# A change to a kernel

A Trainium2 kernel in Tile for eight cores. Each change is traced through the code before it is run; then its result is given, and at the end why.

## The reference

~~~python
import jax, jax.numpy as jnp
from jax import lax
import numpy as np
D_MODEL = 1024
BATCH = 1
SEQ = 512
DEPTH = 1
CHUNK = 64
Q_BLOCK = 2 * CHUNK
MIX_WIDTH = D_MODEL
POOL_WIDTH = MIX_WIDTH // 2
POOL_WINDOWS = (2, 4, 8, 16)
POOL_GROUP = POOL_WIDTH // len(POOL_WINDOWS)
ATTN_WIDTH = MIX_WIDTH - POOL_WIDTH
ATTN_HEADS = 8
HEAD_DIM = ATTN_WIDTH // ATTN_HEADS
IN_WIDTH = POOL_WIDTH + 3 * ATTN_WIDTH + ATTN_HEADS
PEER_HEADS = 8
PEER_KEYS = 128
PEER_EXPERTS = PEER_KEYS * PEER_KEYS
PEER_QUERY = 256
PEER_TOPK = 16
PEER_TOKEN_BLOCK = 128
EPS = 1e-6
kernel_name = "hybrid_pool_fox_peer_block"
def rms_norm(x, g):
    xf = x.astype(jnp.float32)
    y = xf * lax.rsqrt(jnp.mean(xf * xf, axis=-1, keepdims=True) + EPS)
    return (y * g.astype(jnp.float32)).astype(x.dtype)
def pool_mixer(p, w_pool, pool_scale):
    B, S, _ = p.shape
    pf = p.astype(jnp.float32)
    cs = jnp.cumsum(pf, axis=1)
    cs = jnp.concatenate([jnp.zeros_like(cs[:, :1]), cs], axis=1)
    t = jnp.arange(S)
    outs = []
    for gi, w in enumerate(POOL_WINDOWS):
        sl = slice(gi * POOL_GROUP, (gi + 1) * POOL_GROUP)
        start = jnp.maximum(t + 1 - w, 0)
        win_sum = cs[:, 1:, sl] - cs[:, start, sl]
        cnt = (t + 1 - start).astype(jnp.float32)[None, :, None]
        outs.append(win_sum / cnt - pf[:, :, sl])
    pooled = jnp.stack(outs, axis=2).astype(p.dtype)
    y = jnp.einsum('bsgc,gcd->bsgd', pooled, w_pool).reshape(B, S, POOL_WIDTH)
    return y * pool_scale
def forgetting_attention(q, k, v, log_f):
    B, S, H, Dh = q.shape
    F = jnp.cumsum(log_f, axis=1).transpose(0, 2, 1)
    scale = Dh ** -0.5
    outs = []
    for i in range(S // Q_BLOCK):
        q0 = i * Q_BLOCK
        kv_len = q0 + Q_BLOCK
        s = jnp.einsum('bqhd,bkhd->bhqk', q[:, q0:kv_len], k[:, :kv_len]).astype(jnp.float32) * scale
        s = s + F[:, :, q0:kv_len, None] - F[:, :, None, :kv_len]
        qpos = q0 + jnp.arange(Q_BLOCK)
        kpos = jnp.arange(kv_len)
        s = jnp.where(kpos[None, :] <= qpos[:, None], s, -jnp.inf)
        pr = jax.nn.softmax(s, axis=-1)
        outs.append(jnp.einsum('bhqk,bkhd->bqhd', pr.astype(v.dtype), v[:, :kv_len]))
    return jnp.concatenate(outs, axis=1)
def peer_ffn(h, w_query, sub_keys, expert_u, expert_v):
    B, S, D = h.shape
    T = B * S
    ht = h.reshape(T, D)
    q = (ht @ w_query).reshape(T, PEER_HEADS, 2, PEER_QUERY // 2)
    s1 = jnp.einsum('thc,kc->thk', q[:, :, 0], sub_keys[0]).astype(jnp.float32)
    s2 = jnp.einsum('thc,kc->thk', q[:, :, 1], sub_keys[1]).astype(jnp.float32)
    v1, i1 = lax.top_k(s1, PEER_TOPK)
    v2, i2 = lax.top_k(s2, PEER_TOPK)
    cand_s = (v1[..., :, None] + v2[..., None, :]).reshape(T, PEER_HEADS, PEER_TOPK * PEER_TOPK)
    cand_i = (i1[..., :, None] * PEER_KEYS + i2[..., None, :]).reshape(T, PEER_HEADS, PEER_TOPK * PEER_TOPK)
    top_s, top_pos = lax.top_k(cand_s, PEER_TOPK)
    expert_idx = jnp.take_along_axis(cand_i, top_pos, axis=-1)
    gates = jax.nn.softmax(top_s, axis=-1).astype(h.dtype)
    nb = T // PEER_TOKEN_BLOCK
    def block(args):
        xb, idx, g = args
        u = expert_u[idx]
        a = jax.nn.gelu(jnp.einsum('thkd,td->thk', u, xb), approximate=False)
        return jnp.einsum('thk,thkd->td', g * a, expert_v[idx])
    y = lax.map(block, (ht.reshape(nb, PEER_TOKEN_BLOCK, D),
                        expert_idx.reshape(nb, PEER_TOKEN_BLOCK, PEER_HEADS, PEER_TOPK),
                        gates.reshape(nb, PEER_TOKEN_BLOCK, PEER_HEADS, PEER_TOPK)))
    return y.reshape(B, S, D)
def setup_float32(seed: int = 0) -> dict:
    key = jax.random.key(0)
    ks = jax.random.split(key, 16)
    f32 = jnp.float32
    nrm = lambda k, shape, s: jax.random.normal(k, shape, f32) * s
    return {
        "x": jax.random.normal(ks[0], (BATCH, SEQ, D_MODEL), f32),
        "norm1_g": 1.0 + nrm(ks[1], (DEPTH, D_MODEL), 0.02),
        "w_in": nrm(ks[2], (DEPTH, D_MODEL, IN_WIDTH), D_MODEL ** -0.5),
        "b_forget": jax.random.uniform(ks[3], (DEPTH, ATTN_HEADS), f32, 1.0, 4.0),
        "q_norm_g": 1.0 + nrm(ks[4], (DEPTH, ATTN_HEADS, HEAD_DIM), 0.02),
        "k_norm_g": 1.0 + nrm(ks[5], (DEPTH, ATTN_HEADS, HEAD_DIM), 0.02),
        "w_pool": nrm(ks[6], (DEPTH, len(POOL_WINDOWS), POOL_GROUP, POOL_GROUP), POOL_GROUP ** -0.5),
        "pool_scale": 1.0 + nrm(ks[7], (DEPTH, POOL_WIDTH), 0.02),
        "w_out": nrm(ks[8], (DEPTH, MIX_WIDTH, D_MODEL), MIX_WIDTH ** -0.5),
        "norm2_g": 1.0 + nrm(ks[9], (DEPTH, D_MODEL), 0.02),
        "w_query": nrm(ks[10], (DEPTH, D_MODEL, PEER_HEADS * PEER_QUERY), D_MODEL ** -0.5),
        "peer_sub_keys": nrm(ks[11], (DEPTH, 2, PEER_KEYS, PEER_QUERY // 2), (PEER_QUERY // 2) ** -0.5),
        "expert_u": nrm(ks[12], (DEPTH, PEER_EXPERTS, D_MODEL), D_MODEL ** -0.5),
        "expert_v": nrm(ks[13], (DEPTH, PEER_EXPERTS, D_MODEL), PEER_HEADS ** -0.5),
    }
def reference_float32(x, norm1_g, w_in, b_forget, q_norm_g, k_norm_g, w_pool, pool_scale, w_out,
              norm2_g, w_query, peer_sub_keys, expert_u, expert_v):
    B, S, _ = x.shape
    for l in range(DEPTH):
        h = rms_norm(x, norm1_g[l])
        z = h @ w_in[l]
        o = POOL_WIDTH
        z_pool = z[..., :o]
        q = z[..., o:o + ATTN_WIDTH].reshape(B, S, ATTN_HEADS, HEAD_DIM)
        k = z[..., o + ATTN_WIDTH:o + 2 * ATTN_WIDTH].reshape(B, S, ATTN_HEADS, HEAD_DIM)
        v = z[..., o + 2 * ATTN_WIDTH:o + 3 * ATTN_WIDTH].reshape(B, S, ATTN_HEADS, HEAD_DIM)
        f_logit = z[..., o + 3 * ATTN_WIDTH:].astype(jnp.float32) + b_forget[l].astype(jnp.float32)
        log_f = jax.nn.log_sigmoid(f_logit)
        q = rms_norm(q, q_norm_g[l])
        k = rms_norm(k, k_norm_g[l])
        y_pool = pool_mixer(z_pool, w_pool[l], pool_scale[l])
        y_attn = forgetting_attention(q, k, v, log_f).reshape(B, S, ATTN_WIDTH)
        x = x + jnp.concatenate([y_pool, y_attn], axis=-1) @ w_out[l]
        x = x + peer_ffn(rms_norm(x, norm2_g[l]), w_query[l], peer_sub_keys[l], expert_u[l], expert_v[l])
    return x
_drawn_inputs = setup_float32
def setup_float32(seed=0):
    import zlib
    import numpy as np
    out = dict(_drawn_inputs(seed))
    spreads = {}
    factors = {'q_norm_g': 17.762, 'k_norm_g': 17.301, 'pool_scale': 8.341, 'norm2_g': 12.949}
    for name, (base, spread) in spreads.items():
        noise = np.random.default_rng([zlib.crc32(name.encode()), seed]).standard_normal(out[name].shape)
        drawn = base * np.exp(spread * noise) if base else spread * noise
        out[name] = __import__('jax').numpy.asarray(drawn.astype(out[name].dtype))
    for name, factor in factors.items():
        out[name] = (out[name] * factor).astype(out[name].dtype)
    return out
def setup_inputs():
    return {k: jnp.asarray(v).astype(jnp.bfloat16) for k, v in setup_float32(0).items()}
def reference(**inputs):
    out = reference_float32(**{k: v.astype(jnp.float32) for k, v in inputs.items()})
    return jax.tree.map(lambda v: v.astype(jnp.bfloat16), out)
~~~

## The kernel

This version passes the check below. Lines that stand in the diff are not repeated here, as marked.

~~~python
import numpy as np
import concourse.bass as bass
from concourse import mybir
from concourse.kernels.custom_comms.mesh import (
    tile_mesh_allgather_device,
    tile_mesh_alltoall_device,
)
BF = mybir.dt.bfloat16
F32 = mybir.dt.float32
U32 = mybir.dt.uint32
AF = mybir.ActivationFunctionType
OP = mybir.AluOpType
AX = mybir.AxisListType
ALL = ("core_a", "core_b", "hbm")
GROUPS = [list(range(8))]
EPS = 1e-6
NEG = -1e30
def input_shard_spec():
    return {
        "q_norm_g": (None, ALL, None),
        "k_norm_g": (None, ALL, None),
        "b_forget": (None, ALL),
        "w_pool": (None, ("core_a", "core_b"), None, "hbm"),
        "pool_scale": (None, ALL),
        "w_query": (None, None, ALL),
        "expert_u": (None, ALL, None),
        "expert_v": (None, ALL, None),
    }
def _bands():
    out = np.zeros((4, 128, 384), np.float32)
    s = np.arange(128)[:, None]
    t = np.arange(128)[None, :]
    for g, w in enumerate((2, 4, 8, 16)):
        inside = (s <= t) & (s > t - w)
        eye = (s == t).astype(np.float32)
        out[g, :, 0:128] = inside / np.float32(w) - eye
        out[g, :, 128:256] = inside / np.minimum(t + 1, w).astype(np.float32) - eye
        out[g, :, 256:384] = (s > t + 128 - w) / np.float32(w)
    return out
def kernel(tc, ins, outs):
    nc = tc.nc
    x, w_in = ins["x"][0], ins["w_in"][0]
    out = outs[0][0]
    band_dram = nc.inline_tensor(_bands(), name="bands_in")
    pid_s = nc.scalar.partition_id()
    with tc.sbuf_pool(name="keep", bufs=1) as keep:
# ... lines 47 to 53 stand in the diff
        wq = keep.tile([128, 8, 256], BF, name="wq")
        keysT = keep.tile([128, 2, 128], F32, name="keysT")
        h2own = keep.tile([128, 512], BF, name="h2own")
        h2all = keep.tile([128, 8, 512], BF, name="h2all")
        x2r = keep.tile([128, 4, 128], F32, name="x2r")
        io7 = keep.tile([128, 256], U32, name="io7")
        io8 = keep.tile([128, 256], U32, name="io8")
# ... lines 61 to 67 stand in the diff
            wvp = pa.tile([128, 8, 192], BF, name="wvp")
            wf = pa.tile([128, 8, 2], BF, name="wf")
            g1T = pa.tile([128, 8], BF, name="g1T")
            g1f = pa.tile([128, 8], F32, name="g1f")
            gq = pa.tile([64, 1], BF, name="gq")
            gk = pa.tile([64, 1], BF, name="gk")
            gqk = pa.tile([64, 1], F32, name="gqk")
            bfg = pa.tile([128, 1], BF, name="bfg")
            bff = pa.tile([128, 1], F32, name="bff")
            band = pa.tile([128, 384], F32, name="band")
            wp = pa.tile([128, 64], BF, name="wp")
            wpf = pa.tile([128, 64], F32, name="wpf")
            psc = pa.tile([128, 1], BF, name="psc")
# ... lines 81 to 87 stand in the diff
                )
            nc.gpsimd.dma_start(out=g1T[:], in_=ins["norm1_g"][0].rearrange("(k p) -> p k", p=128))
            wv = w_in.rearrange("(k p) c -> p k c", p=128)
            for c0, base in ((0, 512), (64, 1024)):
                nc.scalar.dma_start(
                    out=wi[:, :, c0 : c0 + 64], in_=wv[:, :, bass.ds(pid_s * 64 + base, 64)]
                )
            nc.scalar.dma_start(out=wf[:, :, 0:1], in_=wv[:, :, bass.ds(pid_s + 2048, 1)])
            nc.scalar.dma_start(out=wvp[:, :, 0:64], in_=wv[:, :, bass.ds(pid_s * 64 + 1536, 64)])
            nc.scalar.dma_start(out=wvp[:, :, 64:192], in_=wv[:, :, bass.ds((pid_s // 2) * 128, 128)])
            nc.scalar.dma_start(
                out=band[:], in_=band_dram[bass.ds(pid_s // 2, 1), :, :].rearrange("o p f -> (o p) f")
            )
            nc.gpsimd.memset(identf[:], 0.0)
            nc.gpsimd.affine_select(
                out=identf[:], in_=identf[:], compare_op=OP.not_equal, fill=1.0, base=0,
                pattern=[[-1, 128]], channel_multiplier=1,
            )
            nc.gpsimd.dma_start(out=bfg[:], in_=ins["b_forget"][0:1, :].broadcast_to([128, 1]))
            nc.gpsimd.dma_start(out=gq[:], in_=ins["q_norm_g"][0, 0].unsqueeze(1))
            nc.gpsimd.dma_start(out=gk[:], in_=ins["k_norm_g"][0, 0].unsqueeze(1))
# ... lines 109 to 115 stand in the diff
                out=cmaskb[:], in_=cmaskb[:], compare_op=OP.is_ge, fill=NEG, base=0,
                pattern=[[-1, 128]], channel_multiplier=1,
            )
            nc.gpsimd.dma_start(out=wp[:], in_=ins["w_pool"][0, 0])
# ... lines 120 to 139 stand in the diff
            qklo = pa.tile([128, 8, 128], BF, name="qklo")
            vphi = pa.tile([128, 8, 192], BF, name="vphi")
            fhi = pa.tile([128, 8, 2], BF, name="fhi")
            for k in range(8):
                nc.scalar.activation(qkhi[:, k, :], wi[:, k, :], AF.Copy, scale=g1f[:, k : k + 1])
                nc.vector.scalar_tensor_tensor(
# ... lines 146 to 158 stand in the diff
                    op0=OP.mult, op1=OP.mult, accum_out=ssx[:, j : j + 1],
                )
            nc.vector.tensor_scalar(out=me[:], in0=ssx[:], scalar1=EPS, scalar2=None, op0=OP.add)
            epsme = pa.tile([128, 4], F32, name="epsme")
# ... lines 163 to 172 stand in the diff
            )
# ... lines 174 to 179 stand in the diff
                zqk.append(z)
                for jj in range(2):
                    j = 2 * h + jj
                    for k in range(8):
# ... lines 184 to 206 stand in the diff
                nc.vector.tensor_reduce(
                    out=ssq[:].rearrange("p a s -> p (a s)"), in_=sqz[:], axis=AX.X, op=OP.add
                )
                nc.vector.scalar_tensor_tensor(
                    out=ssq[:], in0=ssq[:], scalar=1.0 / 64,
                    in1=epsme[:, 2 * h : 2 * h + 2].unsqueeze(2).broadcast_to([128, 2, 2]),
                    op0=OP.mult, op1=OP.add,
                )
# ... lines 215 to 288 stand in the diff
                nc.tensor.matmul(
                    s[:, 0:n], qTs[:, 128 * i : 128 * i + 128], kTs[:, 0:n], start=True, stop=False
                )
                nc.tensor.matmul(s[:, n - 128 : n], identb[:], cmaskb[:], start=False, stop=True)
                nm = pa.tile([128, 1], F32, name=f"nm{i}")
                sm = pa.tile([128, 1], F32, name=f"sm{i}")
                pe = pa.tile([128, 512], BF, name=f"pe{i}")
                nc.vector.tensor_reduce(out=nm[:], in_=s[:, 0:n], axis=AX.X, op=OP.max, negate=True)
                nc.scalar.activation(pe[:, 0:n], s[:, 0:n], AF.Exp, bias=nm[:], accum_out=sm[:])
                nc.vector.reciprocal(sm[:], sm[:])
# ... lines 299 to 315 stand in the diff
            for c0 in (256, 0):
                nc.scalar.activation(
                    yf[:, c0 : c0 + 256], y_ps[:, c0 : c0 + 256], AF.Copy, scale=pscf[:]
                )
            nc.scalar.copy(xoT[:], xT[:, :, bass.ds(pid_s * 64, 64)])
            for half in range(2):
                nc.sync.dma_start(
                    out=wo[64 * half : 64 * half + 64, :, :],
                    in_=ins["w_out"][0, 512 * half : 512 * half + 512, :].rearrange(
# ... lines 325 to 344 stand in the diff
                    nc.tensor.matmul(
                        x2p[:, m, :], wo[:, r, 128 * m : 128 * m + 128], Y[:, r, :],
                        start=(r == 0), stop=(r == 7),
                    )
            x2s = pa.tile([128, 64, 8], F32, name="x2s")
            xsq = pa.tile([128, 64, 8], BF, name="xsq")
            r2 = pa.tile([128, 64], F32, name="r2")
            xg = pa.tile([128, 8, 64], F32, name="xg")
            nc.vector.tensor_tensor(
                out=x2s[:].rearrange("p t c -> p c t"), in0=x2p[:], in1=xoT[:], op=OP.add
            )
            nc.scalar.activation(xsq[:], x2s[:], AF.Square)
            nc.vector.tensor_tensor(
# ... lines 358 to 364 stand in the diff
            nc.scalar.activation(r2[:], r2[:], AF.Exp, scale=-0.5)
            nc.vector.tensor_tensor(
                out=h2own[:].rearrange("p (k t) -> p k t", k=8), in0=xg[:],
                in1=r2[:].unsqueeze(1).broadcast_to([128, 8, 64]), op=OP.mult,
            )
# ... lines 370 to 400 stand in the diff
    ) as ps_mm, tc.psum_pool(name="ps_g", bufs=2) as ps_g, tc.psum_pool(
        name="ps_s", bufs=2
    ) as ps_s, tc.psum_pool(name="ps_o", bufs=1) as ps_o:
        qT = pc.tile([128, 2, 512], F32, name="qT")
        for s in range(2):
            qp = ps_mm.tile([128, 512], F32, name="qp", tag="mm")
            for k in range(8):
                nc.tensor.matmul(
                    qp[:].rearrange("p (r t) -> p r t", r=8), wq[:, k, 128 * s : 128 * s + 128],
                    h2all[:, :, 64 * k : 64 * k + 64], start=(k == 0), stop=(k == 7),
                )
            (nc.scalar.copy if s else nc.vector.tensor_copy)(
                qT[:, s, :].rearrange("p (j r i) -> p r j i", r=8, j=4),
                qp[:].rearrange("p (r j i) -> p r j i", r=8, j=4),
            )
        gall = []
        for j in range(4):
            sp = ps_s.tile([128, 512], F32, name="sp", tag="s")
            for s in range(2):
                nc.tensor.matmul(
                    sp[:, 128 * s : 128 * s + 128],
                    qT[:, s, 128 * j : 128 * j + 128],
                    keysT[:, s, :], start=True, stop=True,
                )
            se = pr.tile([128, 256], F32, name="se")
            nc.vector.scalar_tensor_tensor(
                out=se[:].bitcast(U32), in0=sp[:, 0:256].bitcast(U32), scalar=0xFFFFFF80, in1=io7[:],
                op0=OP.bitwise_and, op1=OP.bitwise_or,
            )
            v = pr.tile([128, 2, 16], F32, name="v")
            for s in range(2):
                nc.vector.max(out=v[:, s, 0:8], in_=se[:, 128 * s : 128 * s + 128])
            for s in range(2):
                nc.vector.match_replace(
                    out=se[:, 128 * s : 128 * s + 128], in_to_replace=v[:, s, 0:8],
                    in_values=se[:, 128 * s : 128 * s + 128], imm_value=-3.0e38,
                )
            for s in range(2):
                nc.vector.max(out=v[:, s, 8:16], in_=se[:, 128 * s : 128 * s + 128])
            cd = pr.tile([128, 16, 16], F32, name="cd")
            nc.vector.tensor_tensor(
                out=cd[:], in0=v[:, 0, :].unsqueeze(2).broadcast_to([128, 16, 16]),
                in1=v[:, 1, :].unsqueeze(1).broadcast_to([128, 16, 16]), op=OP.add,
            )
            cf = cd[:].rearrange("p a b -> p (a b)")
            nc.vector.scalar_tensor_tensor(
                out=cf.bitcast(U32), in0=cf.bitcast(U32), scalar=0xFFFFFF00, in1=io8[:],
                op0=OP.bitwise_and, op1=OP.bitwise_or,
            )
            iu = pr.tile([128, 2, 16], U32, name="iu")
            ib = pr.tile([128, 2, 16], BF, name="ib")
            nc.vector.tensor_scalar(
                out=iu[:], in0=v[:].bitcast(U32), scalar1=127, scalar2=None, op0=OP.bitwise_and
            )
            tp = pr.tile([128, 16], F32, name="tp")
            nc.vector.max(out=tp[:, 0:8], in_=cf)
            nc.vector.tensor_copy(ib[:], iu[:])
            nc.vector.match_replace(out=cf, in_to_replace=tp[:, 0:8], in_values=cf, imm_value=-3.0e38)
            nc.vector.max(out=tp[:, 8:16], in_=cf)
            pk = pr.tile([128, 3, 16], BF, name="pk")
            df = pr.tile([128, 16], F32, name="df")
            zz = pr.tile([128, 1], F32, name="zz")
            nc.vector.tensor_scalar(
                out=df[:], in0=tp[:], scalar1=tp[:, 0:1], scalar2=None, op0=OP.subtract
            )
            nc.scalar.activation(df[:], df[:], AF.Exp, accum_out=zz[:])
            pu = pr.tile([128, 2, 16], U32, name="pu")
            pb = pr.tile([128, 2, 16], BF, name="pb")
            nc.vector.tensor_scalar(
                out=pu[:, 0, :], in0=tp[:].bitcast(U32), scalar1=255, scalar2=4,
                op0=OP.bitwise_and, op1=OP.logical_shift_right,
            )
            nc.vector.tensor_scalar(
                out=pu[:, 1, :], in0=tp[:].bitcast(U32), scalar1=15, scalar2=None, op0=OP.bitwise_and
            )
            nc.vector.tensor_copy(pb[:], pu[:])
            nc.vector.reciprocal(zz[:], zz[:])
            oh = pr.tile([128, 2, 16, 16], BF, name="oh")
            for s in range(2):
                nc.vector.tensor_tensor(
                    out=oh[:, s], in0=pb[:, s, :].unsqueeze(1).broadcast_to([128, 16, 16]),
                    in1=ioa[:, s], op=OP.is_equal,
                )
            nc.vector.tensor_scalar(out=pk[:, 2, :], in0=df[:], scalar1=zz[:], scalar2=None, op0=OP.mult)
            for s in range(2):
                nc.vector.tensor_tensor(
                    out=oh[:, s], in0=oh[:, s], in1=ib[:, s, :].unsqueeze(2).broadcast_to([128, 16, 16]),
                    op=OP.mult,
                )
            with nc.allow_low_precision("integers below 128"):
                nc.vector.tensor_reduce(
                    out=pk[:, 0:2, :], in_=oh[:].rearrange("p s a k -> p s k a"), axis=AX.X, op=OP.add
                )
            tpp = ps_s.tile([128, 512], BF, name="tpp", tag="s")
            for m in range(3):
                nc.tensor.transpose(tpp[0:16, 128 * m : 128 * m + 128], pk[:, m, :], identb[:])
            snd = pr.tile([16, 8, 48], BF, name="snd")
            nc.vector.tensor_copy(
# ... lines 499 to 504 stand in the diff
                replica_groups=GROUPS, stream=f"s{j}",
            )
            o1 = pr.tile([128, 128, 16], BF, name="o1")
            o2 = pr.tile([128, 128, 16], BF, name="o2")
            for o, m in ((o1, 0), (o2, 1)):
                nc.vector.tensor_tensor(
                    out=o[:], in0=rcv[:, m, :].unsqueeze(1).broadcast_to([128, 128, 16]), in1=iob[:],
                    op=OP.is_equal,
                )
            nc.vector.tensor_tensor(
                out=o1[:], in0=o1[:], in1=rcv[:, 2, :].unsqueeze(1).broadcast_to([128, 128, 16]), op=OP.mult
            )
            gs = pr.tile([128, 128, 16], BF, name="gs")
            for b in range(4):
                gp = ps_g.tile([128, 4, 128], F32, name="gp", tag="g")
                for t in range(4):
                    nc.tensor.matmul(
                        gp[:, t, :], o2[:, :, 4 * b + t], o1[:, :, 4 * b + t], start=True, stop=True
                    )
                (nc.scalar.copy if b % 2 else nc.vector.tensor_copy)(
                    gs[:, :, 4 * b : 4 * b + 4], gp[:].rearrange("p t e -> p e t")
                )
            ga = pc.tile([128, 8, 256], BF, name=f"ga{j}")
            tile_mesh_alltoall_device(
                tc, ga[:], gs[:].rearrange("p (s l) t -> p s (l t)", s=8), replica_groups=GROUPS,
                stream=f"g{j}",
            )
            gall.append(ga)
        act = pc.tile([128, 16, 512], BF, name="act")
        for l in range(16):
            ap = ps_mm.tile([128, 512], F32, name="ap", tag="mm")
            for k in range(8):
                nc.tensor.matmul(
                    ap[:].rearrange("p (r t) -> p r t", r=8), ut[:, k, 128 * l : 128 * l + 128],
                    h2all[:, :, 64 * k : 64 * k + 64], start=(k == 0), stop=(k == 7),
                )
            nc.scalar.activation(act[:, l, :], ap[:], AF.Gelu)
        for j in range(4):
            pj = pr.tile([128, 16, 128], BF, name="pj")
            nc.vector.tensor_tensor(
                out=pj[:].rearrange("p l (r i) -> p l r i", r=8),
                in0=act[:].rearrange("p l (r j i) -> p l r j i", r=8, j=4)[:, :, :, j, :],
                in1=gall[j][:].rearrange("p r (l i) -> p l r i", l=16),
                op=OP.mult,
            )
            yp = ps_o.tile([128, 2, 512], F32, name="yp", tag="o")
            for dh in range(2):
                for l in range(16):
                    nc.tensor.matmul(
                        yp[:, dh, :], pj[:, l, :], vt[:, l, 512 * dh : 512 * dh + 512],
                        start=(l == 0), stop=(l == 15),
                    )
            ys = pr.tile([128, 1024], BF, name="ys")
            nc.scalar.copy(ys[:, 0:512], yp[:, 0, :])
            nc.vector.tensor_copy(ys[:, 512:1024], yp[:, 1, :])
            yr = pr.tile([128, 8, 128], BF, name="yr")
            tile_mesh_alltoall_device(
                tc, yr[:], ys[:], "R (S i) (c f) -> S (i c) R f", sizes=dict(i=16, c=8),
                replica_groups=GROUPS, stream=f"o{j}",
            )
            yt = pr.tile([128, 128], F32, name="yt")
            fin = pr.tile([128, 128], BF, name="fin")
            fall = pr.tile([128, 8, 128], BF, name="fall")
            nc.vector.tensor_reduce(
                out=yt[:], in_=yr[:].rearrange("p r f -> p f r"), axis=AX.X, op=OP.add
            )
            nc.vector.tensor_tensor(out=fin[:], in0=yt[:], in1=x2r[:, j, :], op=OP.add)
            tile_mesh_allgather_device(
                tc, fall[:], fin[:], "R p f -> S p R f", replica_groups=GROUPS, stream=f"f{j}"
            )
            nc.sync.dma_start(
                out=out.rearrange("t d -> (t d)").rearrange("(r j p f) -> p r j f", r=8, j=4, p=128)[:, :, j, :],
                in_=fall[:],
            )
~~~

## The check

Each version is built for the chip and then run in the instruction-level simulator with its race detector on. The run must end, and the outputs must be finite and agree with the reference within bounds. A version can fail by a data race, a semaphore race, a deadlock, NaN or inf, wrong values, a read of memory that it has not written, or a refusal by the build. The simulator fills memory that was never written with NaN and refuses most reads of bytes that still belong to an earlier tile. Tile gives a tile its slot at its first write; tiles of one tag take their slots in the order in which the code first writes them, while other ready work may be reordered; a deadlock over slots is found when the kernel is built. The race detector takes semaphore waits and drains, with what follows from them, as order. Queue order serves between TensorE's matmuls and transposes, except in the row-tile case below; on another engine it does not order a compute instruction's write after an earlier compute instruction's read, whatever the distance. It also counts as data races, when nothing orders them, two engines on one PSUM bank and 32-partition quadrant, reads included; two matmuls from different row tiles of one tiling mode into one bank and quadrant; and two Pool instructions in which different Q7 cores both read or both write the same 16 partitions, the cores being counted from each operand's start partition. A wait on an engine's compute instruction covers its earlier compute instructions. Most reads of SBUF or PSUM bytes last written under another tensor's name are refused, padding included.

## Change 1, to the kernel above

~~~diff
--- before.py
+++ after.py
@@ -47,7 +47,8 @@
         identf = keep.tile([128, 128], F32, name="identf")
         identb = keep.tile([128, 128], BF, name="identb")
         cmaskb = keep.tile([128, 128], BF, name="cmaskb")
-        trif = keep.tile([128, 512], F32, name="trif")
+        trif = keep.tile([128, 128], F32, name="trif")
+        onesf = keep.tile([128, 128], F32, name="onesf")
         g2T = keep.tile([128, 8], BF, name="g2T")
         ut = keep.tile([128, 8, 2048], BF, name="ut")
         vt = keep.tile([128, 16, 1024], BF, name="vt")
@@ -61,7 +62,11 @@
         ioa = keep.tile([128, 2, 16, 16], BF, name="ioa")
         iob = keep.tile([128, 128, 16], BF, name="iob")
         nc.scalar.preload_act_table_set("natural_log_exp_and_others")
-        with tc.sbuf_pool(name="pa", bufs=1) as pa, tc.psum_pool(name="psA", bufs=4) as psA:
+        with tc.sbuf_pool(name="pa", bufs=1) as pa, tc.psum_pool(
+            name="psA", bufs=3
+        ) as psA, tc.psum_pool(name="psB", bufs=2) as psB, tc.psum_pool(
+            name="psP", bufs=2
+        ) as psP, tc.psum_pool(name="psY", bufs=1) as psY:
             xT = pa.tile([128, 8, 512], BF, name="xT")
             xoT = pa.tile([128, 8, 64], BF, name="xoT")
             wi = pa.tile([128, 8, 128], BF, name="wi")
@@ -81,7 +86,6 @@
             pscf = pa.tile([128, 1], F32, name="pscf")
             wo = pa.tile([128, 8, 1024], BF, name="wo")
             keysb = pa.tile([128, 2, 128], BF, name="keysb")
-            usb = pa.tile([128, 8, 1024], BF, name="usb")
             for j in range(4):
                 nc.sync.dma_start_transpose(
                     out=xT[:, :, 128 * j : 128 * j + 128], in_=x[128 * j : 128 * j + 128, :]
@@ -109,7 +113,7 @@
             nc.gpsimd.memset(trif[:], 1.0)
             nc.gpsimd.affine_select(
                 out=trif[:], in_=trif[:], compare_op=OP.is_ge, fill=0.0, base=0,
-                pattern=[[1, 512]], channel_multiplier=-1,
+                pattern=[[1, 128]], channel_multiplier=-1,
             )
             nc.gpsimd.memset(cmaskb[:], 0.0)
             nc.gpsimd.affine_select(
@@ -120,20 +124,11 @@
             nc.gpsimd.dma_start(out=psc[0:64, :], in_=ins["pool_scale"][0].unsqueeze(1))
             nc.gpsimd.dma_start(out=g2T[:], in_=ins["norm2_g"][0].rearrange("(k p) -> p k", p=128))
             nc.gpsimd.dma_start(out=keysb[:], in_=ins["peer_sub_keys"][0].rearrange("s k c -> k s c"))
-            nc.gpsimd.iota(io7[:], pattern=[[0, 2], [1, 128]], base=0, channel_multiplier=0)
-            nc.gpsimd.iota(io8[:], pattern=[[1, 256]], base=0, channel_multiplier=0)
-            nc.gpsimd.iota(
-                ioa[:], pattern=[[0, 2], [1, 16], [0, 16]], base=0, channel_multiplier=0,
-                allow_small_or_imprecise_dtypes=True,
-            )
-            nc.gpsimd.iota(
-                iob[:], pattern=[[1, 128], [0, 16]], base=0, channel_multiplier=0,
-                allow_small_or_imprecise_dtypes=True,
-            )
             onesq = pa.tile([128, 128], BF, name="onesq")
             epst = pa.tile([128, 1], F32, name="epst")
             nc.vector.memset(onesq[:], 1.0)
             nc.vector.memset(epst[:], EPS)
+            nc.vector.memset(onesf[:], 1.0)
             nc.vector.memset(pscf[64:128, :], 1.0)
             nc.vector.tensor_copy(g1f[:], g1T[:])
             qkhi = pa.tile([128, 8, 128], BF, name="qkhi")
@@ -146,13 +141,14 @@
                     out=qklo[:, k, :], in0=wi[:, k, :], scalar=g1f[:, k : k + 1],
                     in1=qkhi[:, k, :], op0=OP.mult, op1=OP.subtract,
                 )
-            gram = psA.tile([128, 4, 128], F32, name="gram", tag="b")
+            gram = psB.tile([128, 4, 128], F32, name="gram", tag="b")
             ssx = pa.tile([128, 4], F32, name="ssx")
             me = pa.tile([128, 4], F32, name="me")
             for j in range(4):
                 for k in range(8):
                     xs = xT[:, k, 128 * j : 128 * j + 128]
                     nc.tensor.matmul(gram[:, j, :], xs, xs, start=(k == 0), stop=(k == 7))
+            for j in range(4):
                 gj = pa.tile([128, 128], F32, name=f"gj{j}")
                 nc.vector.scalar_tensor_tensor(
                     out=gj[:], in0=gram[:, j, :], scalar=1.0 / 1024, in1=identf[:],
@@ -163,10 +159,20 @@
             nc.vector.tensor_scalar(out=epsme[:], in0=me[:], scalar1=EPS, scalar2=None, op0=OP.mult)
             nc.vector.tensor_tensor(out=fhi[:, :, 0], in0=wf[:, :, 0], in1=g1T[:], op=OP.mult)
             for k in range(8):
-                nc.vector.tensor_scalar(
+                nc.gpsimd.tensor_scalar(
                     out=vphi[:, k, :], in0=wvp[:, k, :], scalar1=g1f[:, k : k + 1],
                     scalar2=None, op0=OP.mult,
                 )
+            nc.gpsimd.iota(io7[:], pattern=[[0, 2], [1, 128]], base=0, channel_multiplier=0)
+            nc.gpsimd.iota(io8[:], pattern=[[1, 256]], base=0, channel_multiplier=0)
+            nc.gpsimd.iota(
+                ioa[:], pattern=[[0, 2], [1, 16], [0, 16]], base=0, channel_multiplier=0,
+                allow_small_or_imprecise_dtypes=True,
+            )
+            nc.gpsimd.iota(
+                iob[:], pattern=[[1, 128], [0, 16]], base=0, channel_multiplier=0,
+                allow_small_or_imprecise_dtypes=True,
+            )
             nc.vector.tensor_copy(identb[:], identf[:])
             nc.vector.scalar_tensor_tensor(
                 out=gqk[:], in0=gq[:], scalar=0.125, in1=gk[:], op0=OP.mult, op1=OP.mult
@@ -174,6 +180,42 @@
             nc.vector.tensor_copy(bff[:], bfg[:])
             nc.vector.tensor_copy(wpf[:], wp[:])
             nc.vector.tensor_copy(pscf[0:64, :], psc[0:64, :])
+            msp = psP.tile([128, 4], F32, name="msp", tag="p")
+            for j in range(4):
+                for k in range(8):
+                    nc.tensor.matmul(
+                        msp[:, j : j + 1], xT[:, k, 128 * j : 128 * j + 128], fhi[:, k, 0:1],
+                        start=(k == 0), stop=(k == 7),
+                    )
+            r1 = pa.tile([128, 4], F32, name="r1")
+            tf = pa.tile([128, 4], F32, name="tf")
+            ab = pa.tile([128, 4], F32, name="ab")
+            nlf = pa.tile([128, 4], F32, name="nlf")
+            nt = pa.tile([128, 4], F32, name="nt")
+            nc.scalar.activation(r1[:], me[:], AF.Ln)
+            nc.scalar.activation(r1[:], r1[:], AF.Exp, scale=-0.5)
+            nc.vector.tensor_tensor(out=tf[:], in0=msp[:], in1=r1[:], op=OP.mult)
+            nc.vector.tensor_scalar(
+                out=tf[:], in0=tf[:], scalar1=bff[:, 0:1], scalar2=None, op0=OP.add
+            )
+            nc.vector.tensor_scalar(
+                out=nt[:], in0=tf[:], scalar1=-1.0, scalar2=0.0, op0=OP.mult, op1=OP.max
+            )
+            nc.vector.scalar_tensor_tensor(
+                out=ab[:], in0=nt[:], scalar=2.0, in1=tf[:], op0=OP.mult, op1=OP.add
+            )
+            nc.scalar.activation(ab[:], ab[:], AF.Exp, scale=-1.0)
+            nc.scalar.activation(ab[:], ab[:], AF.Ln, bias=1.0)
+            nc.vector.tensor_tensor(out=nlf[:], in0=nt[:], in1=ab[:], op=OP.add)
+            pre = pa.tile([128, 4], F32, name="pre")
+            nc.vector.memset(pre[:, 0:1], 0.0)
+            for j in range(3):
+                nc.vector.tensor_tensor(
+                    out=pre[:, j + 1 : j + 2], in0=pre[:, j : j + 1], in1=nlf[:, j : j + 1], op=OP.add
+                )
+            fp = psP.tile([128, 4], F32, name="fp", tag="p")
+            nc.tensor.matmul(fp[:], trif[:], nlf[:], start=True, stop=False)
+            nc.tensor.matmul(fp[:], onesf[:], pre[:], start=False, stop=True)
             zqk = []
             for h in range(2):
                 z = psA.tile([128, 2, 128], F32, name=f"zqk{h}", tag="a")
@@ -184,23 +226,42 @@
                         xs = xT[:, k, 128 * j : 128 * j + 128]
                         nc.tensor.matmul(z[:, jj, :], xs, qkhi[:, k, :], start=(k == 0), stop=False)
                         nc.tensor.matmul(z[:, jj, :], xs, qklo[:, k, :], start=False, stop=(k == 7))
-            msp = psA.tile([128, 4], F32, name="msp", tag="b")
+            vb = pa.tile([128, 4, 64], BF, name="vb")
+            zp = pa.tile([128, 4, 128], F32, name="zp")
             for j in range(4):
+                zvp = psB.tile([128, 192], F32, name="zvp", tag="b")
                 for k in range(8):
                     nc.tensor.matmul(
-                        msp[:, j : j + 1], xT[:, k, 128 * j : 128 * j + 128], fhi[:, k, 0:1],
+                        zvp[:], xT[:, k, 128 * j : 128 * j + 128], vphi[:, k, :],
                         start=(k == 0), stop=(k == 7),
                     )
+                nc.scalar.activation(zp[:, j, :], zvp[:, 64:192], AF.Copy, scale=r1[:, j : j + 1])
+                nc.vector.tensor_scalar(
+                    out=vb[:, j, :], in0=zvp[:, 0:64], scalar1=r1[:, j : j + 1], scalar2=None,
+                    op0=OP.mult,
+                )
+            pool_ps = psB.tile([128, 512], F32, name="pool_ps", tag="b")
+            for j in range(4):
+                o = pool_ps[:, 128 * j : 128 * j + 128]
+                nc.tensor.matmul(
+                    o, zp[:, j, :], band[:, 128:256] if j == 0 else band[:, 0:128],
+                    start=True, stop=(j == 0),
+                )
+                if j:
+                    nc.tensor.matmul(o, zp[:, j - 1, :], band[:, 256:384], start=False, stop=True)
+            pooled = pa.tile([128, 512], F32, name="pooled")
+            nc.scalar.copy(pooled[:], pool_ps[:])
+            y_ps = psY.tile([128, 512], F32, name="y_ps")
+            nc.tensor.matmul(y_ps[0:64, :], wpf[:], pooled[:], start=True, stop=True)
             qTs = pa.tile([65, 512], F32, name="qTs")
             kTs = pa.tile([65, 512], F32, name="kTs")
-            nc.vector.memset(qTs[64:65, :], 1.0)
-            qkTp = psA.tile([128, 512], F32, name="qkTp", tag="a")
+            nc.gpsimd.memset(qTs[64:65, :], 1.0)
             for h in range(2):
                 z = zqk[h]
                 sqz = pa.tile([128, 4, 64], F32, name=f"sqz{h}")
                 ssq = pa.tile([128, 2, 2], F32, name=f"ssq{h}")
                 rqk = pa.tile([128, 2, 2], F32, name=f"rqk{h}")
-                zn = pa.tile([128, 2, 128], F32, name=f"zn{h}")
+                zn = pa.tile([128, 2, 129], F32, name=f"zn{h}")
                 nc.scalar.activation(
                     sqz[:].rearrange("p a c -> p (a c)"), z[:].rearrange("p a c -> p (a c)"), AF.Square
                 )
@@ -215,74 +276,24 @@
                 nc.scalar.activation(rqk[:], ssq[:], AF.Ln)
                 nc.scalar.activation(rqk[:], rqk[:], AF.Exp, scale=-0.5)
                 nc.vector.tensor_tensor(
-                    out=zn[:].rearrange("p a (s c) -> p (a s) c", s=2),
-                    in0=z[:].rearrange("p a (s c) -> p (a s) c", s=2),
-                    in1=rqk[:].rearrange("p a s -> p (a s)").unsqueeze(2).broadcast_to([128, 4, 64]),
+                    out=zn[:, :, 0:128].rearrange("p a (s c) -> p a s c", s=2),
+                    in0=z[:].rearrange("p a (s c) -> p a s c", s=2),
+                    in1=rqk[:].unsqueeze(3).broadcast_to([128, 2, 2, 64]),
                     op=OP.mult,
                 )
+                nc.vector.tensor_copy(zn[:, :, 128], fp[:, 2 * h : 2 * h + 2])
+                qTp = psA.tile([128, 256], F32, name="qTp", tag="a")
+                kTp = psB.tile([128, 256], F32, name="kTp", tag="b")
                 for jj in range(2):
-                    cs = slice(256 * h + 128 * jj, 256 * h + 128 * jj + 128)
-                    nc.tensor.transpose(qkTp[:, cs], zn[:, jj, :], identf[:])
+                    cs = slice(128 * jj, 128 * jj + 128)
+                    nc.tensor.transpose(qTp[0:64, cs], zn[:, jj, 0:64], identf[:])
+                    nc.tensor.transpose(kTp[0:65, cs], zn[:, jj, 64:129], identf[:])
                 cs = slice(256 * h, 256 * h + 256)
+                nc.scalar.copy(kTs[:, cs], kTp[0:65, :])
                 nc.vector.tensor_scalar(
-                    out=qTs[0:64, cs], in0=qkTp[0:64, cs], scalar1=gqk[:, 0:1], scalar2=None, op0=OP.mult
-                )
-                nc.scalar.copy(kTs[0:64, cs], qkTp[64:128, cs])
-            r1 = pa.tile([128, 4], F32, name="r1")
-            tf = pa.tile([128, 4], F32, name="tf")
-            ab = pa.tile([128, 4], F32, name="ab")
-            nlf = pa.tile([128, 4], F32, name="nlf")
-            nt = pa.tile([128, 4], F32, name="nt")
-            nc.scalar.activation(r1[:], me[:], AF.Ln)
-            nc.scalar.activation(r1[:], r1[:], AF.Exp, scale=-0.5)
-            nc.vector.tensor_tensor(out=tf[:], in0=msp[:], in1=r1[:], op=OP.mult)
-            nc.vector.tensor_scalar(
-                out=tf[:], in0=tf[:], scalar1=bff[:, 0:1], scalar2=None, op0=OP.add
-            )
-            nc.vector.tensor_scalar(
-                out=nt[:], in0=tf[:], scalar1=-1.0, scalar2=0.0, op0=OP.mult, op1=OP.max
-            )
-            nc.vector.scalar_tensor_tensor(
-                out=ab[:], in0=nt[:], scalar=2.0, in1=tf[:], op0=OP.mult, op1=OP.add
-            )
-            nc.scalar.activation(ab[:], ab[:], AF.Exp, scale=-1.0)
-            nc.scalar.activation(ab[:], ab[:], AF.Ln, bias=1.0)
-            nc.vector.tensor_tensor(out=nlf[:], in0=nt[:], in1=ab[:], op=OP.add)
-            fp = psA.tile([128, 512], F32, name="fp", tag="b")
-            for j in range(4):
-                nc.tensor.matmul(
-                    fp[64:65, 128 * j : 512], nlf[:, j : j + 1], trif[:, 0 : 512 - 128 * j],
-                    start=(j == 0), stop=(j == 3),
-                )
-            nc.scalar.copy(kTs[64:65, :], fp[64:65, :])
-            vb = pa.tile([128, 4, 64], BF, name="vb")
-            zp = pa.tile([128, 4, 128], F32, name="zp")
-            for h in range(2):
-                zvp = psA.tile([128, 2, 192], F32, name="zvp", tag="b")
-                for jj in range(2):
-                    j = 2 * h + jj
-                    for k in range(8):
-                        nc.tensor.matmul(
-                            zvp[:, jj, :], xT[:, k, 128 * j : 128 * j + 128], vphi[:, k, :],
-                            start=(k == 0), stop=(k == 7),
-                        )
-                    nc.scalar.activation(zp[:, j, :], zvp[:, jj, 64:192], AF.Copy, scale=r1[:, j : j + 1])
-                    nc.vector.tensor_scalar(
-                        out=vb[:, j, :], in0=zvp[:, jj, 0:64], scalar1=r1[:, j : j + 1], scalar2=None,
-                        op0=OP.mult,
-                    )
-            pool_ps = psA.tile([128, 512], F32, name="pool_ps", tag="b")
-            for j in range(4):
-                o = pool_ps[:, 128 * j : 128 * j + 128]
-                nc.tensor.matmul(
-                    o, zp[:, j, :], band[:, 128:256] if j == 0 else band[:, 0:128],
-                    start=True, stop=(j == 0),
-                )
-                if j:
-                    nc.tensor.matmul(o, zp[:, j - 1, :], band[:, 256:384], start=False, stop=True)
-            pooled = pa.tile([128, 512], F32, name="pooled")
-            nc.scalar.copy(pooled[:], pool_ps[:])
-            y_ps = psA.tile([128, 512], F32, name="y_ps", tag="b")
+                    out=qTs[0:64, cs], in0=qTp[0:64, :], scalar1=gqk[:, 0:1], scalar2=None, op0=OP.mult
+                )
+            pes = {}
             for i in (3, 2, 1, 0):
                 n = 128 * i + 128
                 s = psA.tile([128, 512], F32, name="s", tag="a")
@@ -299,17 +310,21 @@
                 nc.vector.tensor_scalar(
                     out=pe[:, 0:n], in0=pe[:, 0:n], scalar1=sm[:], scalar2=None, op0=OP.mult
                 )
-                ptp = psA.tile([128, 4, 128], BF, name="ptp", tag="a")
+                pes[i] = pe
+            for i in (3, 2, 1, 0):
+                pe = pes[i]
+                ptp = psP.tile([128, 4, 128], BF, name="ptp", tag="p")
                 pts = pa.tile([128, 4, 128], BF, name=f"pts{i}")
                 for kk in range(i + 1):
                     nc.tensor.transpose(ptp[:, kk, :], pe[:, 128 * kk : 128 * kk + 128], identb[:])
-                nc.vector.tensor_copy(pts[:, 0 : i + 1, :], ptp[:, 0 : i + 1, :])
+                (nc.scalar.copy if i % 2 else nc.vector.tensor_copy)(
+                    pts[:, 0 : i + 1, :], ptp[:, 0 : i + 1, :]
+                )
                 for kk in range(i + 1):
                     nc.tensor.matmul(
                         y_ps[64:128, 128 * i : 128 * i + 128], vb[:, kk, :], pts[:, kk, :],
                         start=(kk == 0), stop=(kk == i),
                     )
-            nc.tensor.matmul(y_ps[0:64, :], wpf[:], pooled[:], start=True, stop=True)
             yT = pa.tile([128, 8, 64], BF, name="yT")
             Y = pa.tile([128, 8, 64], BF, name="Y")
             yf = yT[:].rearrange("p s t -> p (s t)")
@@ -325,20 +340,28 @@
                         "(r p) d -> p r d", p=64
                     ),
                 )
-            for e in range(4):
+            for e in range(3):
                 nc.sync.dma_start_transpose(
                     out=ut[:, :, 256 * e : 256 * e + 256],
                     in_=ins["expert_u"][0, 256 * e : 256 * e + 256, :],
                 )
             tile_mesh_alltoall_device(tc, Y[:], yT[:], replica_groups=GROUPS, stream="y")
             nc.sync.dma_start(out=wq[:], in_=ins["w_query"][0].rearrange("(k p) c -> p k c", p=128))
-            for e in range(4):
+            usb = vt[:, 6:16, :]
+            def load_u(e):
                 nc.sync.dma_start(
                     out=usb[:, 2 * e : 2 * e + 2, :],
-                    in_=ins["expert_u"][0, 1024 + 256 * e : 1280 + 256 * e, :].rearrange(
+                    in_=ins["expert_u"][0, 768 + 256 * e : 1024 + 256 * e, :].rearrange(
                         "(l p) d -> p l d", p=128
                     ),
                 )
+            def turn_u(pool, tag, e, copy):
+                up = pool.tile([128, 8, 128], BF, name="up", tag=tag)
+                for k in range(8):
+                    nc.tensor.transpose(up[:, k, :], usb[:, e, 128 * k : 128 * k + 128], identb[:])
+                copy(ut[:, :, 768 + 128 * e : 896 + 128 * e], up[:])
+            for e in range(3):
+                load_u(e)
             x2p = psA.tile([128, 8, 64], F32, name="x2p", tag="a")
             for m in range(8):
                 for r in range(8):
@@ -358,7 +381,7 @@
                 out=xg[:], in0=x2s[:].rearrange("p t c -> p c t"),
                 in1=g2T[:].unsqueeze(2).broadcast_to([128, 8, 64]), op=OP.mult,
             )
-            ssp = psA.tile([128, 512], F32, name="ssp", tag="b")
+            ssp = psP.tile([128, 512], F32, name="ssp", tag="p")
             for m in range(8):
                 nc.tensor.matmul(ssp[:, 0:64], onesq[:], xsq[:, :, m], start=(m == 0), stop=(m == 7))
             nc.scalar.activation(r2[:], ssp[:, 0:64], AF.Ln, scale=1.0 / 1024, bias=epst[:])
@@ -370,31 +393,30 @@
             tile_mesh_allgather_device(
                 tc, h2all[:], h2own[:], "R p f -> S p R f", replica_groups=GROUPS, stream="h"
             )
-            kps = psA.tile([128, 512], BF, name="kps", tag="b")
+            kps = psB.tile([128, 512], BF, name="kps", tag="b")
             for s in range(2):
                 nc.tensor.transpose(kps[:, 128 * s : 128 * s + 128], keysb[:, s, :], identb[:])
             nc.vector.tensor_copy(keysT[:].rearrange("p s c -> p (s c)"), kps[:, 0:256])
-            for e in range(8):
-                up = psA.tile([128, 8, 128], BF, name="up", tag="b")
-                for k in range(8):
-                    nc.tensor.transpose(up[:, k, :], usb[:, e, 128 * k : 128 * k + 128], identb[:])
-                (nc.scalar.copy if e % 3 == 2 else nc.vector.tensor_copy)(
-                    ut[:, :, 1024 + 128 * e : 1152 + 128 * e], up[:]
-                )
+            for e in range(6):
+                turn_u(psB, "b", e, nc.scalar.copy if e % 3 == 2 else nc.vector.tensor_copy)
             xrp = psA.tile([128, 4, 128], F32, name="xrp", tag="a")
             for j in range(4):
                 nc.tensor.transpose(
                     xrp[:, j, :], x2s[:, 16 * j : 16 * j + 16, :].rearrange("p i c -> p (i c)"), identf[:]
                 )
             nc.scalar.copy(x2r[:], xrp[:])
-            for l in range(0, 16, 4):
-                nc.vector.tensor_copy(vt[0:1, l, 0:2], h2all[0:1, 0, 0:2])
+            for e in (3, 4):
+                nc.vector.tensor_copy(usb[0:1, 2 * e, 0:2], h2all[0:1, 0, 0:2])
+                load_u(e)
+            def load_v(l0, l1):
+                nc.vector.tensor_copy(vt[0:1, l0, 0:2], h2all[0:1, 0, 0:2])
                 nc.sync.dma_start(
-                    out=vt[:, l : l + 4, :],
-                    in_=ins["expert_v"][0, 128 * l : 128 * l + 512, :].rearrange("(l p) d -> p l d", p=128),
-                )
-        _peer(tc, out, keep, h2all, wq, keysT, ut, vt, x2r, identb, io7, io8, ioa, iob)
-def _peer(tc, out, keep, h2all, wq, keysT, ut, vt, x2r, identb, io7, io8, ioa, iob):
+                    out=vt[:, l0:l1, :],
+                    in_=ins["expert_v"][0, 128 * l0 : 128 * l1, :].rearrange("(l p) d -> p l d", p=128),
+                )
+            load_v(0, 6)
+        _peer(tc, out, keep, h2all, wq, keysT, ut, vt, x2r, identb, io7, io8, ioa, iob, turn_u, load_v)
+def _peer(tc, out, keep, h2all, wq, keysT, ut, vt, x2r, identb, io7, io8, ioa, iob, turn_u, load_v):
     nc = tc.nc
     with tc.sbuf_pool(name="pc", bufs=1) as pc, tc.sbuf_pool(name="pr", bufs=2) as pr, tc.psum_pool(
         name="ps_mm", bufs=2
@@ -499,6 +521,11 @@
                 snd[:].rearrange("p r (m i) -> p m r i", m=3),
                 tpp[0:16, 0:384].rearrange("p (m r i) -> p m r i", m=3, r=8),
             )
+            if j == 0:
+                for e in range(6, 10):
+                    turn_u(ps_g, "g", e, nc.scalar.copy if e % 2 else nc.vector.tensor_copy)
+                load_v(6, 11)
+                load_v(11, 16)
             rcv = pr.tile([128, 3, 16], BF, name="rcv")
             tile_mesh_alltoall_device(
                 tc, rcv[:].rearrange("p m i -> p (m i)"), snd[:], "R k S i -> S (R k) i",
~~~

### Trace

1. The hunks in order.
 - `trif` shrinks to [128,128]; `onesf` is new.
 - PSUM is split into psA 3, psB 2, psP 2 and psY 1.
 - `usb` leaves `pa`.
 - The `trif` pattern follows its new width.
 - The four iotas move below the `vphi` loop; `onesf` gets a memset.
 - `gram` goes to tag "b" of psB, and its reads go into a second loop.
 - `vphi` moves to `nc.gpsimd.tensor_scalar`.
 - `msp`, the gate chain and `fp` move up, and `pre` is new; `fp` becomes [128,4].
 - `zvp` becomes one tile per j, and the pooling moves up.
 - The memset of `qTs[64:65, :]` moves to gpsimd.
 - `zn` gains column 128, and `qTp`/`kTp` replace `qkTp`.
 - Attention splits into two loops over i.
 - `usb` becomes `vt[:, 6:16, :]`, with `load_u`, `turn_u` and `load_v`, partly called in `_peer`.

2. PSUM space. 3 + 2 + 2 + 1 = 8 slots, each at most 2 KiB: `gram` is 4·128·4 = 2048 B, `s` is 2048 B, `up` is 8·128·2 = 2048 B. That is all eight banks. In `_peer`, ps_mm 2, ps_g 2, ps_s 2 and `yp` with two banks also make 8. SBUF loses 16 KiB of `usb` and 1.5 KiB of `trif`, gains 0.5 KiB, and the rest is small. Closed.

3. Can slots deadlock? Tag "a" order is zqk0, zqk1, qTp0, qTp1, s3 and on. qTp0 takes the third slot. qTp1 needs zqk0 free, and its readers, `sqz0` and `zn0`, need only SBUF and `z`. s3 then needs zqk1 free, whose readers need nothing from s3. Tag "b" is gram, zvp0 to zvp3, pool_ps, kTp0, kTp1, kps, up0 to up5. zvp1 needs gram free; zvp2 needs zvp0 read by `zp` and `vb`, which need `r1` and so `me`. No cycle. Tag "p" is msp, fp, ptp3, ptp2, ptp1, ptp0, ssp. ptp3 needs msp, read by `tf`; ptp2 needs fp, read by both `zn` copies, which precede scores. Closed.

4. Does the new F agree? `trif[s,t]` is 1 for t ≥ s, so `fp[t,j]` is the prefix of `nlf` inside block j. `pre` column 0 is 0, column 1 is nlf0, column 3 is nlf0+nlf1+nlf2, and the `onesf` matmul sums these over partitions, which gives the total of earlier blocks. The first matmul has start=True, the second start=False in the same columns, so it adds. The value is −F at the key. Copied to `zn[:, :, 128]`, it becomes row 64 of `kTp` through `zn[:, jj, 64:129]` (65 columns to 65 partitions). `kTs[:, cs]` takes all 65 rows, and `qTs` row 64 is 1. The term F of the query cancels in softmax, so the score is as needed.

5. Who writes `zn`? Columns 0 to 127 by the multiply, column 128 by the copy from `fp[:, 2h:2h+2]`; the transposes read 0:64 and 64:129, all written. The multiply has one PSUM input and one SBUF input. `zn[:, :, 0:128]` keeps the stride 129 as a 4-D pattern of [128,2,2,64]. Legal.

6. Banks with groups. `y_ps[0:64]` takes the pooling matmul early, `y_ps[64:128]` the attention ones. These are different quadrants, and contraction is 128 in both, so one row tile; a `first_mm` on the upper half leaves the lower bits alone, as the Trainium skill's PSUM page gives zero regions per quadrant. `zvp` is read by ScalarE and VectorE in one bank; Tile serializes same-bank pairs of two engines within one tile. Closed.

7. `usb` over `vt`. load_u(0) fills usb 0 to 1 from rows 768 to 1023; load_u(4) fills usb 8 to 9 from 1792 to 2047. turn_u(0) writes `ut` columns 768 to 895, turn_u(9) writes 1920 to 2047; the transposing DMAs with e up to 2 cover 0 to 767. No gap. load_v(0,6) touches vt 0 to 5, outside `usb`. load_v(6,11) overwrites usb 0 to 4, turned in `kernel`; load_v(11,16) overwrites usb 5 to 9, whose last readers are turn_u(5) to turn_u(9), written in the code before it. All is one tile `vt`, so the write after read is tracked. `identb`, `vt`, `ut` and `h2all` live in `keep`, so the closures stay valid after `pa` closes.

8. `vphi` on gpsimd: `wvp`, `g1f` and `vphi` are in SBUF, with no PSUM operand, all starting at partition 0. The iotas also start at 0 with 128 partitions. Between these, core k always serves partitions 16k to 16k+15. No conflict among them.

9. Now `nc.gpsimd.memset(qTs[64:65, :], 1.0)`. With cores counted from the operand's start, core 0 writes partition 64. The neighbours on Pool are 128-partition writes such as `nc.gpsimd.iota(iob[:], ...)`, where core 4 writes partitions 64 to 79. Is there a wait between? `qTs` is a fresh tile of `pa` with bufs=1 and this is its first write; it reads nothing, so no tile dependency gives it a wait. The Trainium skill's GPSIMD page states that consecutive Pool instructions are no barrier between Q7 cores: a core starts the next one when its own share is done.

10. Does placement rescue it? In code order it follows `iob`, a large iota of 2048 elements per partition. Moved earlier, its neighbours would be a `vphi` multiply, or the affine_select or memset of `cmaskb` or `trif`, all on partitions 0 to 127. Waits of the `vphi` loop are on the `wvp` DMA and on VectorE's `g1f`; they do not name a Pool instruction that covers the preceding full-width write. The later readers of `qTs` order PE after Pool, not Pool against Pool. So core 0 and core 4 both write the 16 partitions 64 to 79 unordered, which the check counts as a data race, though the bytes differ. Before the change this memset stood on VectorE, where no such rule applies.

11. Weighing. Slots, values, coverage of `ut` and reuse of `vt` all hold. The remaining fault is the Pool memset at partition 64 beside full-width Pool writes, with no dependency to bring a wait. It could be spared only by a wait that the printed lines do not show. The forecast is that the race detector reports it first.

Verdict before the run: it fails with a data race (chance of passing: 33 in 100).

### Result

The version passed the check.

## Why change 1 passed

A near version gave wrong values:

~~~text
AssertionError: relative error 4.502589e+00 > 2e-2
assert 4.502588934641585 < 0.02
~~~

From that version to this one:

~~~diff
--- before.py
+++ after.py
@@ -409,5 +409,5 @@
                 nc.vector.tensor_copy(usb[0:1, 2 * e, 0:2], h2all[0:1, 0, 0:2])
                 load_u(e)
-            for l0, l1 in ((0, 6), (6, 11), (11, 16)):
+            def load_v(l0, l1):
                 nc.vector.tensor_copy(vt[0:1, l0, 0:2], h2all[0:1, 0, 0:2])
                 nc.sync.dma_start(
@@ -415,6 +415,7 @@
                     in_=ins["expert_v"][0, 128 * l0 : 128 * l1, :].rearrange("(l p) d -> p l d", p=128),
                 )
-        _peer(tc, out, keep, h2all, wq, keysT, ut, vt, x2r, identb, io7, io8, ioa, iob, turn_u)
-def _peer(tc, out, keep, h2all, wq, keysT, ut, vt, x2r, identb, io7, io8, ioa, iob, turn_u):
+            load_v(0, 6)
+        _peer(tc, out, keep, h2all, wq, keysT, ut, vt, x2r, identb, io7, io8, ioa, iob, turn_u, load_v)
+def _peer(tc, out, keep, h2all, wq, keysT, ut, vt, x2r, identb, io7, io8, ioa, iob, turn_u, load_v):
     nc = tc.nc
     with tc.sbuf_pool(name="pc", bufs=1) as pc, tc.sbuf_pool(name="pr", bufs=2) as pr, tc.psum_pool(
@@ -524,4 +525,6 @@
                 for e in range(6, 10):
                     turn_u(ps_g, "g", e, nc.scalar.copy if e % 2 else nc.vector.tensor_copy)
+                load_v(6, 11)
+                load_v(11, 16)
             rcv = pr.tile([128, 3, 16], BF, name="rcv")
             tile_mesh_alltoall_device(
~~~

The easiest place to break is `usb = vt[:, 6:16, :]`: the staged rows of `expert_u` sit in the same bytes that `expert_v` will fill. The `load_v` for rows 6 to 15 must come, in the order the code is written, after the last `turn_u` that reads them.

In this version `kernel` turns e = 0 to 5 and calls only `load_v(0, 6)`, which touches no staged row. At j == 0, `_peer` runs `turn_u` for e = 6 to 9, and only then `load_v(6, 11)` and `load_v(11, 16)`. Those write usb rows 0 to 4 and 5 to 9, so the tracker sees each as a write after the transposes that read them.

The near version looped over `((0, 6), (6, 11), (11, 16))` in `kernel`, while e = 6 to 9 were still unturned. The later transposes then read `expert_v` rows as `expert_u`, so `ut` columns 1536 to 2047 were wrong: relative error 4.5. The message reports values and no race, as fits accesses that were ordered as written. The deciding rule comes from the code and that run: Tile orders conflicting accesses to the same bytes of one tile by program order and cannot know which contents a read was meant to get.

Neither the printed lines nor a run shows why the detector accepted the `qTs[64:65, :]` memset on Pool; a wait between it and the full-width Pool writes would account for it.

The trace in hindsight. Steps 9 and 10 went wrong on `nc.gpsimd.memset(qTs[64:65, :], 1.0)`. The core count was right: core 0 writes partition 64, and core 4 serves partitions 64 to 79 in a full-width write. But the check counts such a pair only when nothing orders it. The trace assumed no order because `qTs` is fresh and reads nothing, and treated a missing data dependency as a missing wait without settling the memset's neighbours in the schedule.

The printed code shows that the memset is written after the `vphi` multiplies, which wait on `g1f`, and after the four iotas, but it does not print the waits Tile emits, so step 10's word "unordered" was not established. Step 11 then put this possible fault above a pass. The pass settles nothing about a chip; the hazard is real there if no wait stands between.

Step 7 visited the decisive place and holds: its row counts are right, and it notes that the last `turn_u` calls are written before `load_v(11,16)`. That placement is what makes the tracking of `vt` give the right content. Step 4's sign and prefix check are right.

To carry over. When a staging buffer is carved out of another tensor's bytes, list the last program-order reader of each staged row and check that the refill is written after it, because dependency tracking orders the accesses as written and cannot notice a refill placed too early.
